# A change to a kernel

A Trainium2 kernel in raw Bass. Each change is traced through the code before it is run; then its result is given, and at the end why.

## The inputs

From the reference program:

~~~python
D_MODEL = 1024
BATCH = 1
SEQ = 256
DEPTH = 1
N_ATTN_HEADS = 8
HEAD_DIM = 64
D_ATTN = N_ATTN_HEADS * HEAD_DIM
MOBA_BLOCK = 256
MOBA_TOPK = 3
Q_CHUNK = 16
N_BUCKETS = 32
MAX_EXACT = N_BUCKETS // 2
MAX_DISTANCE = 128
D_LRU = D_MODEL // 2
N_LRU_BLOCKS = 8
LRU_BLOCK = D_LRU // N_LRU_BLOCKS
LRU_CONV_W = 4
LRU_C = 8.0
D_MIX = D_ATTN + D_LRU
D_IN_PROJ = 3 * D_ATTN + 2 * D_LRU
D_FF = 2816
FFN_CONV_W = 3
RMS_EPS = 1e-6
DEPTH_2 = 2
GRID_W = 64
NA_HEADS = 16
NA_HEAD_DIM = D_MODEL // NA_HEADS
NA_WIN_H = 8
NA_WIN_W = 16
MLA_HEADS = 16
MLA_Q_LORA = D_MODEL // 4
MLA_KV_LORA = D_MODEL // 8
MLA_NOPE = 64
MLA_ROPE = 32
MLA_V = 64
ROPE_THETA = 10000.0
Q_BLOCK = 128
FFN_DIM = 2816
N_EXPERTS = 8
TOP_K = 2
EXPERT_DIM = 1792
NORM_EPS = 1e-6
_drawn_inputs = setup_inputs
def setup_inputs(seed=0):
    out = dict(first_inputs(seed))
    for name, value in second_inputs(seed + 1).items():
        if name != "x":
            out[name + "_2"] = value
    return out
def setup_inputs(seed=0):
    import zlib
    import numpy as np
    out = dict(_drawn_inputs(seed))
    spreads = {}
    factors = {'b_r': 8.0,
     'b_i': 8.0,
     'b_conv_ffn': 3.061,
     'b_ada_2': 3.505,
     'na_rpb_2': 8.0,
     'mla_q_norm_2': 8.0,
     'mla_w_uq_2': 3.033,
     'mla_kv_norm_2': 8.0,
     'final_norm_2': 5.568}
    for name, (base, spread) in spreads.items():
        noise = np.random.default_rng([zlib.crc32(name.encode()), seed]).standard_normal(out[name].shape)
        drawn = base * np.exp(spread * noise) if base else spread * noise
        out[name] = __import__('jax').numpy.asarray(drawn.astype(out[name].dtype))
    for name, factor in factors.items():
        out[name] = (out[name] * factor).astype(out[name].dtype)
    return out
~~~

## The kernel

This version passes the check below. Parts that the changes do not touch are left out, as marked.

~~~python
import math
from contextlib import ExitStack
import numpy as np
import concourse.bass as bass
from concourse import mybir
F32 = mybir.dt.float32
F32R = mybir.dt.float32r
I32 = mybir.dt.int32
ALU = mybir.AluOpType
ACT = mybir.ActivationFunctionType
AXX = mybir.AxisListType.X
P = 128
S = 256
NT = S // P
D = 1024
KT = D // P
# ... lines 17 to 29 left out
GW = 64
GR = S // GW
RPB_H, RPB_W = 15, 31
# ... lines 33 to 35 left out
NE = 8
# ... lines 37 to 40 left out
PASS_CHUNKS = 24
NEG = -1.0e30
CHUNK = 2048
NRAW, NSPLIT, NADA = 4, 2, 2
MOE_RAW, MOE_SPLIT = NRAW + NADA, NSPLIT + 1
# ... lines 46 to 57 left out
W_MLO = W_UKV + 1
W_MOE = W_MLO + 4
# ... lines 60 to 88 left out
C_ID, C_IOTA, C_TRI, C_ONE = 0, 128, 256, 384
C_NAM = 512
C_COS = C_NAM + GW
C_SIN = C_COS + 32
C_LT = C_SIN + 32
C_EID = C_LT + 64
C_HOT = C_EID + 8
C_ALL = C_HOT + S
def shape_constants():
# ... lines 98 to 104 left out
    first = np.clip(col - 8, 0, GW - 16)
# ... lines 106 to 121 left out
STAGES = [0, 1, 2, 3, 4, "m", 5]
TILES_OF = {s: 3 if s == "m" else KT for s in STAGES}
# ... lines 124 to 126 left out
TURNED0 = before(lambda s: NT * ((TILES_OF[s] + 3) // 4))
# ... lines 128 to 130 left out
XN0 = {s: NT * n for n, s in enumerate(STAGES)}
# ... lines 132 to 140 left out
class ExpertChunk:
    def __init__(self, base, reg=None, per=0):
        assert per % MOE_RAW == 0 and per % MOE_SPLIT == 0
        self.n = base if reg is None else base + reg * per
        at, part = base % MOE_RAW, base % MOE_SPLIT
# ... lines 146 to 153 left out
class Chain:
    def __init__(self, eng, sem):
        self.eng, self.sem, self.n = eng, sem, 0
    def count(self):
        return self.n
    def mark(self, ins):
        ins.then_inc(self.sem, 1)
        self.n += 1
        return self.count()
    def after(self, mark):
        self.eng.wait_ge(self.sem, mark)
    def link(self, ins):
        self.after(self.mark(ins))
def blocks(nc, a, out):
    ctx = ExitStack()
    with ctx:
# ... lines 170 to 183 left out
        def sem(name):
            if name not in sems:
                sems[name] = ctx.enter_context(nc.semaphore(name))
            return sems[name]
# ... lines 188 to 194 left out
        xn = at("xn", NT * D, offset=xn_at).rearrange("p (t n) -> p t n", t=NT)
# ... lines 196 to 199 left out
        ahi, alo = (f.rearrange("p (k s) -> p k s", k=KT) for f in (ahi_flat, alo_flat))
# ... lines 201 to 209 left out
        cst = at("cst", C_ALL)
# ... lines 211 to 214 left out
        def u(name, cols, dt=F32, parts=P):
            o = here[0]
            here[0] += (cols * 4 + 31) // 32 * 32
            assert here[0] <= nc.sbuf_usable_end, (name, here[0], nc.sbuf_usable_end)
            return at(name, cols, dt, offset=o, parts=parts)
# ... lines 220 to 251 left out
        HB = H2 // 2
# ... lines 253 to 267 left out
        xhi = u("xhi", NT * D, F32R).rearrange("p (t n) -> p t n", t=NT)
        xlo = at("xlo", NT * D, F32R, offset=xn_at).rearrange("p (t n) -> p t n", t=NT)
# ... lines 270 to 273 left out
        dchi, dclo = u("dchi", D, F32R), u("dclo", D, F32R)
        y = u("y", NT * D).rearrange("p (t n) -> p t n", t=NT)
        pick = u("pick", NT * P, F32R).rearrange("p (t s) -> p t s", t=NT)
# ... lines 277 to 286 stand in the diff
        eidi = u("eidi", 16, I32)
        core = {1: core1, 2: core2, 3: core3}
        ps = ctx.enter_context(nc.psum_tensor("ps", [P, 8, 512], F32))
        ident = cst[:, C_ID:C_ID + P]
        ones = cst[:, C_ONE:C_ONE + P]
# ... lines 292 to 296 left out
        sume = small[:, 40:72].rearrange("p (h t) -> p h t", t=NT)
        rsum = small[:, 72:104].rearrange("p (h t) -> p h t", t=NT)
        nmx = small[:, 104:136].rearrange("p (h t) -> p h t", t=NT)
# ... lines 300 to 359 left out
        moe_in = [sem(f"moe_in{s}") for s in range(MOE_RAW)]
# ... lines 361 to 372 left out
        def _(sp):
# ... lines 374 to 379 left out
            def load_expert(c, src, reg=None, per=0):
# ... lines 381 to 383 left out
                elif ck.first_use:
                    sp.wait_ge(lo_done, 2 * (W_MOE + c - NRAW + 1))
                else:
                    sp.wait_ge(moe_lo, ck.n + 1)
                    if reg is not None:
                        sp.sem_inc(sem("sync_step"), 1)
                k, n = expert_shape(c)
                sp.dma_start(view(raws[ck.slot], k, n), src).then_inc(moe_in[ck.slot], 16)
            def load_ada(layer, j):
                g = layer * ADA_CHUNKS + j
                sp.wait_ge(ada_used, g + 1)
                part, k = j // KT, j % KT
# ... lines 396 to 418 left out
            sp.dma_start(cst, a["consts"]).then_inc(sem("cst_in"), 16)
# ... lines 420 to 425 left out
            def load_bias2(hb, r):
                for i in range(GR):
                    rp = a["na_rpb_2"]
                    first = (hb * HB * RPB_H + i + 7 - r) * RPB_W + 15 - (GW - 1)
# ... lines 430 to 445 left out
            for c in range(at_, W_MOE):
# ... lines 447 to 449 left out
            def expert_chunk(c, e):
                if c < 16:
                    j, part, half = c // 4, c % 4 // 2, c % 2
                    return gu[:, bass.ds(e, 1), 4 * half:4 * half + 4, part * ED + j * EC:part * ED + (j + 1) * EC]\
# ... lines 454 to 460 stand in the diff
            sp.wait_ge(sem("roped"), 1)
# ... lines 462 to 473 stand in the diff
            sp.wait_ge(sem("result"), NT)
            sp.dma_start(out[0].rearrange("(t p) n -> p t n", p=P), xn).then_inc(sem("stored"), 16)
            sp.wait_ge(sem("stored"), 16)
        @block.tensor
        def _(pe):
# ... lines 479 to 495 left out
            def rows_block(c, k, k_tiles, width, at_k, first, last, bhi, blo, t, mine):
                ck = Chunk(c)
                h, l = (view(w[ck.half], k_tiles, width) for w in (whi, wlo))
                tok = slice(t * P, t * P + P)
# ... lines 500 to 514 left out
            def transposes(s, tiles=KT, between=None):
                for t in range(NT):
                    pe.wait_ge(sem("xn_ready"), XN0[s] + t + 1)
                    for k in range(tiles):
                        m = pe.transpose(ps[:, TURN_BANK[s] + 2 * t + k // 4, k % 4 * P:(k % 4 + 1) * P],
                                         xn[:, t, k * P:(k + 1) * P], ident)
                        if k in (3, tiles - 1):
                            m.then_inc(sem("turned"), 1)
# ... lines 523 to 558 left out
            def sum_columns(layer, parts, bank, n0=0):
                pe.wait_ge(ada_used, NADA + ADA_CHUNKS * layer + KT * (max(parts) // 2 + 1))
# ... lines 561 to 567 left out
            def sum_gate(layer, g, bank):
                part = 2 + 3 * g
# ... lines 570 to 694 left out
            for c in range(2):
                if c == 1:
                    pe.wait_ge(sem("gate_read1"), 2)
# ... lines 698 to 703 left out
            def mla_columns(h):
                if h >= 2:
                    pe.wait_ge(sem("a_qkT"), h - 1)
                for w, src in enumerate((qtok, ktok)):
                    for t in range(NT):
                        m = pe.transpose(ps[0:QKW, 6 + h % 2, w * S + t * P:w * S + (t + 1) * P],
                                         src[:, t, h, :], ident)
# ... lines 711 to 714 left out
            output_projection(W_MLO, KT, ahi, alo, 4)
            transposes(5)
            pe.wait_ge(sem("router_ready"), 1)
# ... lines 718 to 739 stand in the diff
                return ck
            def gather(count):
                pe.wait_ge(sem("pick_ready"), count)
                for t in range(NT):
                    for part in (xhi, xlo):
                        for n in range(2):
# ... lines 746 to 753 stand in the diff
            def combine(t):
                for n in range(2):
                    for d in (dchi, dclo):
                        m = pe.matmul(ps[:, 6 + n, :], pickT[:, t * P:(t + 1) * P], d[:, n * 512:(n + 1) * 512],
                                      start=(d is dchi), stop=(d is dclo))
                m.then_inc(sem("combined"), 1)
            def turn_gated(q):
# ... lines 761 to 769 stand in the diff
                for j in range(4):
                    if j >= 2:
                        pe.wait_ge(sem("ge_ready"), (j + 3) + 4 * p)
                    elif j == 0:
                        pe.wait_ge(sem("gc_ready"), 4 + 4 * p)
                    for part in range(2):
                        for half in range(2):
                            ck = begin_expert(4 * j + 2 * part + half, p)
# ... lines 778 to 829 left out
        def _(act):
            def split(c, halves=(0, 1)):
# ... lines 832 to 834 left out
                for q in halves:
                    if c >= NSPLIT:
                        act.wait_ge(mm_done, 2 * (c - NSPLIT) + (q + 1 if same else 2))
                    act.activation(part_of(whi[ck.half], c, q), part_of(raws[ck.slot], c, q), ACT.Copy).then_inc(hi_done, 1)
            def split_expert(c, reg=None, per=0):
                ck = ExpertChunk(c, reg, per)
                act.wait_ge(moe_in[ck.slot], 16 * ck.loads)
                if ck.first_half and ck.half >= NSPLIT:
                    act.wait_ge(sem("logits"), 1)
                elif ck.first_half:
                    act.wait_ge(mm_done, 2 * (W_MOE + c - NSPLIT + 1))
                else:
                    act.wait_ge(moe_mm, ck.n - (MOE_SPLIT - 1))
                k, n = expert_shape(c)
                act.activation(whi[ck.half][:, 0:k * n], raws[ck.slot][:, 0:k * n], ACT.Copy).then_inc(moe_hi, 1)
            def square(s, t, src, n=D):
                act.activation(xn[:, t, 0:n], src, ACT.Square, accum_out=ss[:, t:t + 1]).then_inc(sem("sum_squares"), 1)
                act.wait_ge(sem("sum_squares"), SQUARED[s, t])
                act.activation(std[:, t:t + 1], ss[:, t:t + 1], ACT.Sqrt, scale=1.0 / n, bias=epsc).then_inc(sem("std"), 1)
            def sqrt_table():
                act.activation(small[:, 1:2], epsc, ACT.Sqrt)
            def modulate(s, t, k0, k1, scale, shift=None):
                for k in range(k0, k1):
                    src = ps[:, TURN_BANK[s] + 2 * t + k // 4, k % 4 * P:(k % 4 + 1) * P]
                    m = act.activation(hm[:, k, t * P:(t + 1) * P], src, ACT.Identity, scale=scale[:, k:k + 1],
                                       bias=shift[:, k:k + 1] if shift is not None else 0.0)
# ... lines 861 to 866 stand in the diff
                if last:
                    act.wait_ge(sem("tile_done"), s)
                    square(f"r{s - 1}", 0, ps[:, 4:6, :].rearrange("p b n -> p (b n)"))
                if s:
                    first(0)
                    first(1)
                    act.wait_ge(sem("x_ready"), NT * (s - 1) + 1)
                else:
                    act.wait_ge(sem("x_in"), 16)
                square(s, 0, x[:, 0])
                if last:
                    act.wait_ge(mm_done, 2 * last)
                    square(f"r{s - 1}", 1, ps[:, 6:8, :].rearrange("p b n -> p (b n)"))
# ... lines 880 to 885 stand in the diff
                    second(0)
                    act.wait_ge(sem("x_ready"), NT * (s - 1) + 2)
                    square(s, 1, x[:, 1])
                else:
# ... lines 890 to 895 stand in the diff
                modulate(s, 1, 4, 6, scale, shift)
                act.wait_ge(sem("low_mod"), LOW0[s] + 3)
                high(2, 4, slice(P, S))
                modulate(s, 1, 6, KT, scale, shift)
                for n in range(2):
                    act.wait_ge(sem("high_mod"), HIGH0[s] + 2 + n)
                    high(4 + 2 * n, 6 + 2 * n)
                if s:
                    second(1)
                else:
                    first(1)
                    second(0)
                    second(1)
# ... lines 909 to 918 left out
            act.dma_start(gvec, a["g_post_mix"][0:1, :].broadcast_to([P, D])).then_inc(sem("gvec_in"), 16)
# ... lines 920 to 924 left out
            for c in range(10):
                split(c + 2)
                if c == 1:
# ... lines 928 to 930 left out
                    act.activation(lamw[:, 1], lamw[:, 0], ACT.Exp, scale=-1.0).then_inc(sem("lam_exp"), 1)
# ... lines 932 to 940 left out
                if c in (5, 6):
# ... lines 942 to 944 left out
                    for k in range(LT):
                        m = act.activation(dst[:, k], ps[:, 2 * g + k // 2, k % 2 * S:(k % 2 + 1) * S], ACT.Sigmoid,
                                           bias=vec(name)[:, k:k + 1])
# ... lines 948 to 953 left out
                if c == 8:
                    act.wait_ge(sem("tanh_a"), LT)
                    for k in range(LT):
                        act.activation(lru[2][:, k], lru[2][:, k], ACT.Exp, scale=sp8[:, k:k + 1]).then_inc(sem("exp_a"), 1)
# ... lines 958 to 976 left out
                act.activation(o, i, ACT.Gelu_apprx_tanh if c < 4 else ACT.Copy).then_inc(sem("in_free"), 1)
            act.wait_ge(sem("lru_v"), 1)
            act.activation(lru[4], lru[4], ACT.Sqrt).then_inc(sem("lru_sqrt"), 1)
            def attention(n, scale, side=None):
                heads, causal, seg = attention_plan(n)
                biased = n != 3
                for i in range(-1 if side else 0, heads + 5):
                    if side and 0 <= i + 1 < heads:
                        side(i + 1)
                    if 0 <= i < heads:
# ... lines 987 to 989 left out
                        for s, (qt, col, w) in enumerate(seg):
                            src = core[n][0][:, i % 2, col:col + w] if biased else ps[:, i % 2, col:col + w]
                            m = act.activation(core[n][1][:, i % 3, col:col + w], src, ACT.Exp,
                                               scale=1.0 if biased else scale,
                                               bias=(mx if biased else nmx)[:, i, qt:qt + 1],
                                               accum_out=sume[:, i, qt:qt + 1])
# ... lines 996 to 1009 left out
                    if 0 <= h < heads and h % 2 == 1:
                        j = h // 2
                        act.wait_ge(sem("a_pv"), HEADS0[n] + h + 1)
                        act.activation(ahi[:, j], ps[:, 4 + j % 2, 0:S], ACT.Copy).then_inc(sem("a_ohi"), 1)
# ... lines 1014 to 1021 left out
            for k in range(LT):
                act.wait_ge(sem("lru_out"), k + 1)
                act.activation(ahi[:, LT + k], lru[0][:, k], ACT.Copy).then_inc(sem("lru_hi"), 1)
            sh_a, sc_a, sh_f, sc_f = (mod[:, n * KT:(n + 1) * KT] for n in range(4))
            down(W_OUT, 4)
            norm(1, halves(W_UP), halves(W_UP + 1), vec("g_pre_ffn"))
            act.dma_start(gvec, a["g_post_ffn"][0:1, :].broadcast_to([P, D])).then_inc(sem("gvec_in"), 16)
# ... lines 1029 to 1037 left out
            def gated_hi(j, stage):
                act.wait_ge(sem(f"pr_ready{stage}"), j + 2)
                act.activation(ghi[:, 2 * j:2 * j + 2, :], pr, ACT.Copy).then_inc(sem(f"pr_hi{stage}"), 1)
# ... lines 1041 to 1066 left out
            for c in range(12):
# ... lines 1068 to 1078 left out
                act.activation(o, i, ACT.Copy).then_inc(sem("qkv2_free"), 1)
# ... lines 1080 to 1091 left out
            for t in range(NT):
                for w, (c0, n) in enumerate(((0, QL), (QL, KVL))):
                    act.activation(xn[:, t, 512 + c0:512 + c0 + n], xn[:, t, c0:c0 + n], ACT.Square,
                                   accum_out=ssm[:, 2 * w + t:2 * w + t + 1]).then_inc(sem("act_ssm"), 1)
            act.wait_ge(sem("act_ssm"), 4)
            act.activation(stm[:, 0:2], ssm[:, 0:2], ACT.Sqrt, scale=1.0 / QL, bias=epsc).then_inc(sem("stdm"), 1)
            act.activation(stm[:, 2:4], ssm[:, 2:4], ACT.Sqrt, scale=1.0 / KVL, bias=epsc).then_inc(sem("stdm"), 1)
# ... lines 1099 to 1112 left out
            for t in range(NT):
                for n in range(4):
                    m = act.activation(ktok[:, t, 4 * n:4 * n + 4, 0:HD],
                                       ps[:, 4 * t + n, :].rearrange("p (h d) -> p h d", d=2 * HD)[:, :, 0:HD], ACT.Copy)
            m.then_inc(sem("k_rows"), 1)
            split(W_MLO + 1)
            def mla_columns(h):
                act.wait_ge(sem("a_qkmm"), h + 1)
# ... lines 1121 to 1139 stand in the diff
                for k in range(4, KT):
                    m = act.activation(hc[:, k], ps[:, 7, (k - 4) * P:(k - 3) * P], ACT.Identity,
                                       scale=sc_f[:, k:k + 1], bias=sh_f[:, k:k + 1])
                m.then_inc(sem("hc_high"), 1)
            def gathered_hi(count):
                act.wait_ge(sem("hc_f32"), count)
                act.activation(hchi[:, 0:4], hc[:, 0:4], ACT.Copy).then_inc(sem("hc_hi"), 1)
                act.wait_ge(sem("hc_high"), count)
                act.activation(hchi[:, 4:KT], hc[:, 4:KT], ACT.Copy).then_inc(sem("hc_hi"), 1)
            def turned_hi(q, p):
                act.wait_ge(sem("ge_turned"), (5 + q) + 4 * p)
# ... lines 1151 to 1160 stand in the diff
                    if c in (3, 7, 11, 15):
                        j = c // 4
                        act.wait_ge(moe_mm, (c + 1) + PASS_CHUNKS * p)
                        act.wait_ge(sem("ge_ready"), (j + 3) + 4 * p)
                        act.activation(sg[:, j % 2], ps[:, 2 * j % 4, 0:EC], ACT.Silu).then_inc(sem("sg_ready"), 1)
                    if c == 12:
                        act.wait_ge(sem("pick_turned"), 1 + p)
                        act.activation(pickT, ps[:, 6, 0:S], ACT.Copy).then_inc(sem("pickT_ready"), 1)
# ... lines 1169 to 1180 left out
                    if c == PASS_CHUNKS - 1:
                        act.wait_ge(moe_mm, PASS_CHUNKS + PASS_CHUNKS * p)
                        act.activation(dchi, ps[:, 4:6, :].rearrange("p b n -> p (b n)"), ACT.Copy).then_inc(sem("dc_hi"), 1)
# ... lines 1184 to 1188 left out
        def _(ve):
            own = Chain(ve, sem("ve_own"))
            def split(c, halves=(0, 1)):
                ck = Chunk(c)
                for q in halves:
                    ve.wait_ge(hi_done, 2 * c + q + 1)
                    ve.tensor_tensor(part_of(wlo[ck.half], c, q), part_of(raws[ck.slot], c, q),
                                     part_of(whi[ck.half], c, q).bitcast(F32), ALU.subtract).then_inc(lo_done, 1)
            def split_expert(c, reg=None, per=0):
                ck = ExpertChunk(c, reg, per)
                ve.wait_ge(moe_hi, ck.n + 1)
                k, n = expert_shape(c)
                ve.tensor_tensor(wlo[ck.half][:, 0:k * n], raws[ck.slot][:, 0:k * n],
                                 whi[ck.half][:, 0:k * n].bitcast(F32), ALU.subtract).then_inc(moe_lo, 1)
# ... lines 1203 to 1205 left out
            def normed(s, t):
                root(s, t)
                ve.tensor_scalar(xn[:, t], x[:, t], rstd[:, t:t + 1], None, ALU.mult).then_inc(sem("xn_ready"), 1)
            def modulated(o, src, k, scale, shift):
                if shift is None:
                    return ve.tensor_scalar(o, src, scale[:, k:k + 1], None, ALU.mult)
                return ve.tensor_scalar(o, src, scale[:, k:k + 1], shift[:, k:k + 1], ALU.mult, ALU.add)
            def modulate(s, t, k0, k1, scale, shift=None):
                for k in range(k0, k1):
                    src = ps[:, TURN_BANK[s] + 2 * t + k // 4, k % 4 * P:(k % 4 + 1) * P]
                    m = modulated(hm[:, k, t * P:(t + 1) * P], src, k, scale, shift)
# ... lines 1217 to 1222 stand in the diff
                    first(0)
                    normed(s, 0)
                    if s < 3:
                        first(1)
                    residual(1)
                else:
                    normed(0, 0)
                    normed(0, 1)
                ve.wait_ge(sem("turned"), TURNED0[s] + 1)
                modulate(s, 0, 0, 4, scale, shift)
                if s:
                    normed(s, 1)
                else:
                    first(0)
                ve.wait_ge(sem("aT_hi"), HI0[s] + 1)
                own.mark(low(0, 4, slice(0, P)))
                if between:
                    between()
                ve.wait_ge(sem("turned"), TURNED0[s] + 3)
                modulate(s, 1, 0, 2, scale, shift)
                modulate(s, 1, 2, 4, scale, shift)
                for n in range(2):
                    ve.wait_ge(sem("aT_hi"), HI0[s] + 2 + n)
                    low(2 * n, 2 * n + 2, slice(P, S)).then_inc(sem("aT_ready"), 1)
                for n in range(2, 4):
                    ve.wait_ge(sem("aT_hi"), HI0[s] + 2 + n)
                    low(2 * n, 2 * n + 2).then_inc(sem("aT_ready"), 1)
                if not 0 < s < 3:
                    first(1)
                second(0)
                second(1)
            def halves(c):
                return lambda q: split(c, (q,))
            def modulate_part(layer, j):
                g = layer * ADA_CHUNKS + j
                part, k = j // KT, j % KT
# ... lines 1259 to 1268 left out
            ve.sem_inc(ada_used, NADA)
            ve.sem_inc(moe_lo, MOE_RAW)
            ve.sem_inc(sem("pr_ready1"), 1)
            ve.sem_inc(sem("pr_ready3"), 1)
            ve.sem_inc(sem("gu_free1"), 2)
            ve.sem_inc(sem("gu_free3"), 2)
# ... lines 1275 to 1285 left out
            ve.sem_inc(sem("tbl_ready"), 1)
            ve.sem_inc(sem("rel_read"), 1)
            ve.wait_ge(sem("wri_dma"), 64)
            ve.sem_inc(sem("wri_in"), 1)
# ... lines 1290 to 1305 left out
            for c in range(10):
                split(c + 2)
                if c < 2:
# ... lines 1309 to 1320 left out
                    ve.sem_inc(sem("in_free"), 1)
# ... lines 1322 to 1330 left out
            def shifts(layer, parts, bank, count, n0=0):
                ve.wait_ge(sem(f"mod_sum{layer}"), count)
# ... lines 1333 to 1339 left out
                ve.sem_inc(sem(f"mod_read{layer}"), 1)
            def attention(n, scale, bias=None, late=None, also=None):
                heads, causal, seg = attention_plan(n)
                for i in range(heads + 5):
# ... lines 1344 to 1370 left out
                    if 0 <= h < heads:
                        ve.wait_ge(sem("a_exp"), HEADS0[n] + h + 1)
                        ve.reciprocal(rsum[:, h, :], sume[:, h, :]).then_inc(sem("a_rsum"), 1)
# ... lines 1374 to 1395 left out
            ve.sem_inc(sem("mix_ready"), 1)
            def residual_norm(s):
                def residual(t):
# ... lines 1399 to 1403 left out
                    ve.tensor_tensor(x[:, t], x[:, t], xn[:, t], ALU.add).then_inc(sem("x_ready"), 1)
                return residual
            def residual_gate(s, first):
                gate = gate_row[(s - 2) // 2][(s - 2) % 2]
                def residual(t):
                    if t == 0:
                        ve.wait_ge(sem("tile_done"), s + 1)
                    else:
                        ve.wait_ge(mm_done, 2 * first)
                    o = ps[:, 4 + 2 * t:6 + 2 * t, :].rearrange("p b n -> p (b n)")
                    own.link(ve.tensor_tensor(xn[:, t], o, gate, ALU.mult))
                    ve.tensor_tensor(x[:, t], x[:, t], xn[:, t], ALU.add).then_inc(sem("x_ready"), 1)
                return residual
# ... lines 1417 to 1431 left out
            sh_a, sc_a, sh_f, sc_f = (mod[:, n * KT:(n + 1) * KT] for n in range(4))
            norm(1, halves(W_UP), halves(W_UP + 1), vec("g_pre_ffn"), None, residual_norm(0))
            def taps(j):
# ... lines 1435 to 1445 left out
                ve.sem_inc(sem("conv_done"), 1)
                ve.sem_inc(sem("gu_free1"), 1)
            def product(j, stage):
                if stage == 1:
                    ve.wait_ge(sem("gelu_done"), j + 1)
                    other = cv[:, 1]
                else:
                    ve.wait_ge(sem("silu_done"), j + 1)
                    ve.wait_ge(mm_done, 2 * (W_GU + 2 * j + 2))
                    other = ps[:, 2 * (j % 2) + 1, :].rearrange("p (f s) -> p f s", f=2)
                if j:
                    ve.wait_ge(sem(f"gT_ready{stage}"), j)
                ve.tensor_tensor(pr, cv[:, 0], other, ALU.mult).then_inc(sem(f"pr_ready{stage}"), 1)
                if stage == 3:
                    ve.wait_ge(sem("pr_ready3"), j + 2)
                    ve.sem_inc(sem("gu_free3"), 1)
# ... lines 1462 to 1502 left out
            ve.sem_inc(sem("mix_ready2"), 1)
            ve.wait_ge(sem("mix_ready2"), 1)
            ve.sem_inc(sem("ada_free1"), 1)
# ... lines 1506 to 1524 left out
            for t in range(NT):
                own.mark(ve.tensor_scalar(xn[:, t, 0:QL], xn[:, t, 0:QL], rsm[:, t:t + 1], None, ALU.mult))
                ve.tensor_scalar(xn[:, t, QL:QL + KVL], xn[:, t, QL:QL + KVL], rsm[:, 2 + t:3 + t], None, ALU.mult)\
                    .then_inc(sem("xn_ready"), 1)
            own.after(own.count())
            lora = vecs[:, VEC["q_norm"][3]:VEC["q_norm"][3] + 3]
            ve.wait_ge(sem("turned"), TURNED0["m"] + NT)
# ... lines 1532 to 1556 left out
            ve.sem_inc(sem("roped"), 1)
            for t in range(NT):
                k_rope = qtok[:, t, H2:NH3, HD:QKW].broadcast_to([P, H2, ROPE])
                own.mark(ve.tensor_copy(ktok[:, t, :, HD:QKW], k_rope))
            own.after(own.count())
            ve.wait_ge(sem("k_rows"), 1)
            for t in range(NT):
                for n in range(4):
                    own.mark(ve.tensor_copy(v3[:, t, n * 256:(n + 1) * 256].rearrange("p (h d) -> p h d", d=HD),
                                            ps[:, 4 * t + n, :].rearrange("p (h d) -> p h d", d=2 * HD)[:, :, HD:2 * HD]))
# ... lines 1567 to 1572 stand in the diff
            own.link(ve.memset(y, 0.0))
            for buffer in (dchi, dclo, pickT):
                own.mark(ve.tensor_copy(buffer, y[:, 0, 0:buffer.shape[-1]]))
            own.mark(ve.memset(wcol, 0.0))
# ... lines 1577 to 1633 stand in the diff
            own.link(ve.tensor_copy(eidf[:, 0:NE], cst[:, C_EID:C_EID + NE]))
            for j in range(3):
                own.mark(ve.scalar_tensor_tensor(which[:, j], order, float(j), over, ALU.is_equal, ALU.mult))
            own.link(ve.tensor_scalar(tmp2, place, -float(P), None, ALU.add))
            part = [P, 3, NE]
            for t in range(NT):
                for n, src in enumerate((tmp2, wts)):
                    own.mark(ve.tensor_tensor(mine[:, n, t], which, src[:, t:t + 1, :].broadcast_to(part), ALU.mult))
            own.mark(ve.tensor_tensor(ids, which, cst[:, C_EID:C_EID + NE].rearrange("p (o e) -> p o e", o=1).broadcast_to(part), ALU.mult))
            own.after(own.count())
            own.mark(ve.tensor_reduce(places_, mine[:, 0], AXX, ALU.add))
            own.mark(ve.tensor_reduce(wcol[:, :, 1 + NE:4 + NE], mine[:, 1], AXX, ALU.add))
            own.mark(ve.tensor_reduce(eidf[:, NE:NE + 3], ids, AXX, ALU.add))
            own.after(own.count())
            own.link(ve.tensor_scalar(posn[:, :, NE:NE + 3], places_, -1.0, None, ALU.add))
# ... lines 1649 to 1656 stand in the diff
                m.then_inc(sem("hc_f32"), 1)
            def gathered_lo(half, n):
                k = slice(4 * half, 4 * half + 4)
                ve.wait_ge(sem("hc_hi"), n)
                ve.tensor_tensor(hclo[:, k], hc[:, k], hchi[:, k].bitcast(F32), ALU.subtract).then_inc(sem("hc_ready"), 1)
            def add_y(t, col):
                for n in range(2):
                    o = y[:, t, n * 512:(n + 1) * 512]
                    m = ve.scalar_tensor_tensor(o, ps[:, 6 + n, :], wcol[:, t, bass.ds(col, 1)], o, ALU.mult, ALU.add)
                m.then_inc(sem("y_added"), 1)
            for name in ("ge_turned", "ge_ready", "gc_ready"):
# ... lines 1668 to 1677 stand in the diff
                ve.tensor_tensor(gclo[:, 4 * q:4 * q + n].rearrange("p k s -> p (k s)"), ps[:, q, 0:n * P],
                                 gchi[:, 4 * q:4 * q + n].rearrange("p k s -> p (k s)").bitcast(F32), ALU.subtract)\
                    .then_inc(sem("gc_ready"), 1)
            ve.wait_ge(sem("experts_known"), 1)
            passes = number_of_passes(ve)
            with ve.Fori(0, passes) as p:
                for c in range(PASS_CHUNKS):
# ... lines 1685 to 1718 left out
            for t in range(NT):
                own.link(ve.tensor_tensor(y[:, t], y[:, t], gate_row[1][1], ALU.mult))
                ve.tensor_tensor(x[:, t], x[:, t], y[:, t], ALU.add).then_inc(sem("x_final"), 1)
# ... lines 1722 to 1727 left out
        def _(po):
            def attention(n):
                heads, causal, seg = attention_plan(n)
                for h in range(heads):
                    po.wait_ge(sem("a_rsum"), HEADS0[n] + h + 1)
                    for qt, col, w in seg:
                        v = core[n][1][:, h % 3, col:col + w]
                        m = po.tensor_scalar(v, v, rsum[:, h, qt:qt + 1], 1.0, ALU.mult, ALU.mult)
                    m.then_inc(sem("a_norm"), 1)
            attention(1)
            for hb in range(2):
                po.wait_ge(sem(f"bias2_in{hb}"), 16 * GR * GR)
                mask = cst[:, C_NAM:C_NAM + GW].rearrange("p (o j) -> p o j", o=1).broadcast_to([P, NT * GR, GW])
                for h in range(HB):
# ... lines 1742 to 1754 stand in the diff
    "c": _rows("c_2", 8),
    "g_pre_mix": _rows("g_pre_mix", 8),
    "g_pre_ffn": _rows("g_pre_ffn", 8),
# ... lines 1758 to 1786 left out
~~~

## The check

Each version is built for the chip and then run in the instruction-level simulator with its race detector on. The run must end, and the outputs must be finite and agree with the reference within bounds. A version can fail by a data race, a semaphore race, a deadlock, NaN or inf, wrong values, a read of memory that it has not written, or a refusal by the build. The simulator fills memory that was never written with NaN and refuses most reads of bytes that still belong to an earlier tile.

## Change 1, to the kernel above

~~~diff
--- before.py
+++ after.py
@@ -277,10 +277,8 @@
         pickT = u("pickT", S, F32R)
         rw = u("rw", 32 * NE).rearrange("p (r n) -> p r n", r=32)
         rtr = u("rtr", KT * NE)
-        rthi = u("rthi", KT * NE, F32R).rearrange("p (k e) -> p k e", k=KT)
-        rtlo = u("rtlo", KT * NE, F32R).rearrange("p (k e) -> p k e", k=KT)
+        rt16 = u("rt16", KT * 2 * NE, F32R).rearrange("p (k e) -> p k e", k=KT)
         cmp_ = u("cmp", 4 * NT * NE * NE)
-        lgT = u("lgT", S, parts=NE)
         posn = u("posn", NT * 12).rearrange("p (t n) -> p t n", t=NT)
         wcol = u("wcol", NT * 12).rearrange("p (t n) -> p t n", t=NT)
         eidf = u("eidf", 16)
@@ -454,7 +452,7 @@
                         .rearrange("p e k n -> p (e k) n")
                 k0 = 2 * (c - 16) if c < 22 else 12 + c - 22
                 return dn[:, bass.ds(e, 1), k0:k0 + expert_shape(c)[0], :].rearrange("p e k n -> p (e k) n")
-            for c in range(MOE_SPLIT):
+            for c in range(MOE_RAW):
                 load_expert(c, expert_chunk(c, 0))
             sp.wait_ge(sem("experts_known"), 1)
             sp.wait_ge(lo_done, 2 * W_MOE)
@@ -462,12 +460,12 @@
             passes = number_of_passes(sp)
             with sp.Fori(0, passes) as p:
                 e = sp.value_load(eidi[0:1, bass.ds(p, 1)], min_val=0, max_val=NE - 1)
-                for c in range(MOE_SPLIT, PASS_CHUNKS):
+                for c in range(MOE_RAW, PASS_CHUNKS):
                     load_expert(c, expert_chunk(c, e), p, PASS_CHUNKS)
                 e2 = sp.value_load(eidi[0:1, bass.ds(p + 1, 1)], min_val=0, max_val=NE - 1)
-                for c in range(MOE_SPLIT):
+                for c in range(MOE_RAW):
                     load_expert(PASS_CHUNKS + c, expert_chunk(c, e2), p, PASS_CHUNKS)
-            for c in range(MOE_SPLIT):
+            for c in range(MOE_RAW):
                 ck = ExpertChunk(c, passes, PASS_CHUNKS)
                 sp.wait_ge(moe_in[ck.slot], 16 * ck.loads)
                 sp.sem_inc(sem("sync_step"), 1)
@@ -718,22 +716,22 @@
             for k in range(KT):
                 if k % 2 == 0:
                     pe.wait_ge(sem("aT_ready"), AT0[5] + k // 2 + 1)
-                pe.matmul(ps[0:NE, 6, 0:S], rthi[:, k], ahi[:, k], start=(k == 0), stop=False)
-                pe.matmul(ps[0:NE, 6, 0:S], rtlo[:, k], ahi[:, k], start=False, stop=False)
-                m = pe.matmul(ps[0:NE, 6, 0:S], rthi[:, k], alo[:, k], start=False, stop=(k == KT - 1))
-            m.then_inc(sem("logits"), 1)
-            pe.wait_ge(sem("logits_read"), 1)
-            for t in range(NT):
-                m = pe.transpose(ps[:, 4, t * NE:(t + 1) * NE], lgT[:, t * P:(t + 1) * P], ident[0:NE, 0:NE])
+                for t in range(NT):
+                    tok = slice(t * P, t * P + P)
+                    o = ps[:, 4 + t, 0:2 * NE]
+                    if k < KT - 1:
+                        pe.matmul(o, ahi[:, k, tok], rt16[:, k], start=(k == 0), stop=False)
+                    m = pe.matmul(o[:, 0:NE], alo[:, k, tok], rt16[:, k, 0:NE], start=False, stop=False)
+                    if k == KT - 1:
+                        m = pe.matmul(o, ahi[:, k, tok], rt16[:, k], start=False, stop=True)
             m.then_inc(sem("logits"), 1)
             pe.wait_ge(sem("chosen"), 1)
-            sel = [rw[:, 8 + t, :] for t in range(NT)]
+            sel = rw[:, 8:10, :].rearrange("p t e -> p (t e)")
             tri = cst[:, C_TRI:C_TRI + P]
-            pe.matmul(ps[:, 5, 0:NE], tri, sel[0], start=True, stop=True)
-            pe.matmul(ps[:, 5, NE:2 * NE], tri, sel[1], start=True, stop=False)
-            pe.matmul(ps[:, 5, NE:2 * NE], ones, sel[0], start=False, stop=True)
-            pe.matmul(ps[:, 5, 2 * NE:3 * NE], ones, sel[0], start=True, stop=False)
-            pe.matmul(ps[:, 5, 2 * NE:3 * NE], ones, sel[1], start=False, stop=True).then_inc(sem("places"), 1)
+            pe.matmul(ps[:, 5, 0:NE], tri, sel[:, 0:NE], start=True, stop=True)
+            pe.matmul(ps[:, 5, NE:2 * NE], tri, sel[:, NE:2 * NE], start=True, stop=False)
+            pe.matmul(ps[:, 5, NE:2 * NE], ones, sel[:, 0:NE], start=False, stop=True).then_inc(sem("places"), 1)
+            pe.matmul(ps[:, 4, 0:2 * NE], ones, sel, start=True, stop=True).then_inc(sem("totals"), 1)
             def begin_expert(c, p):
                 ck = ExpertChunk(c, p, PASS_CHUNKS)
                 pe.wait_ge(moe_lo, ck.n + 1 + MOE_RAW)
@@ -746,8 +744,20 @@
                             m = pe.matmul(ps[:, 6 + n, :], pick[:, t, :], part[:, t, n * 512:(n + 1) * 512],
                                           start=(t == 0 and part is xhi), stop=(t == NT - 1 and part is xlo))
                 m.then_inc(sem("gathered"), 1)
+            def gather_turned():
+                pe.wait_ge(sem("pick_ready"), 1)
+                for k in range(KT):
+                    for part in (xhi, xlo):
+                        if part is xlo and k == 0:
+                            pe.wait_ge(sem("x_lo"), NT)
+                        for t in range(NT):
+                            m = pe.matmul(ps[:, 6 + k // 4, k % 4 * P:(k % 4 + 1) * P], part[:, t, k * P:(k + 1) * P],
+                                          pick[:, t, :], start=(t == 0 and part is xhi), stop=(t == NT - 1 and part is xlo))
+                    if k == 3:
+                        m.then_inc(sem("gathered_first"), 1)
+                m.then_inc(sem("gathered_turned"), 1)
             def turn_gathered(count):
-                pe.wait_ge(sem("rows_copied"), count)
+                pe.wait_ge(sem("rows_copied"), count - 1)
                 for k in range(KT):
                     m = pe.transpose(ps[:, 6 + k // 4, k % 4 * P:(k % 4 + 1) * P], hrow[:, k * P:(k + 1) * P], ident)
                 m.then_inc(sem("gathered_turned"), 1)
@@ -761,9 +771,7 @@
                 for k in range(4 * q, min(4 * q + 4, ET)):
                     m = pe.transpose(ps[:, q, (k - 4 * q) * P:(k - 4 * q + 1) * P], ge[:, k * P:(k + 1) * P], ident)
                 m.then_inc(sem("ge_turned"), 1)
-            pe.wait_ge(sem("x_lo"), 1)
-            gather(1)
-            turn_gathered(1)
+            gather_turned()
             pe.wait_ge(sem("experts_known"), 1)
             passes = number_of_passes(pe)
             with pe.Fori(0, passes) as p:
@@ -861,6 +869,9 @@
                 m.then_inc(sem("high_mod"), 1)
             def high(k0, k1, tok=slice(0, S)):
                 act.activation(ahi[:, k0:k1, tok], hm[:, k0:k1, tok], ACT.Copy).then_inc(sem("aT_hi"), 1)
+            def row_hi(t):
+                act.wait_ge(sem("xn_ready"), XN0[5] + t + 1)
+                act.activation(xhi[:, t], xn[:, t], ACT.Copy).then_inc(sem("x_hi"), 1)
             def norm(s, first, second, scale, shift=None):
                 last = {1: W_UP, 2: W_QKV}.get(s)
                 sqrt_table()
@@ -880,6 +891,8 @@
                 if s == 0:
                     square(s, 1, x[:, 1])
                     act.wait_ge(sem("vecs_ready"), 1)
+                if s == 5:
+                    row_hi(0)
                 act.wait_ge(sem("turned"), TURNED0[s] + 2)
                 modulate(s, 0, 4, KT, scale, shift)
                 if s:
@@ -890,6 +903,8 @@
                     first(0)
                 act.wait_ge(sem("low_mod"), LOW0[s] + 1)
                 high(0, 4, slice(0, P))
+                if s == 5:
+                    row_hi(1)
                 act.wait_ge(sem("low_mod"), LOW0[s] + 2)
                 high(0, 2, slice(P, S))
                 act.wait_ge(sem("turned"), TURNED0[s] + 4)
@@ -1121,19 +1136,18 @@
                 if h >= 2:
                     act.wait_ge(sem("a_score"), HEADS0[3] + h - 1)
                 act.activation(qkT[0:QKW, h % 2], ps[0:QKW, 6 + h % 2, :], ACT.Copy).then_inc(sem("a_qkT"), 1)
+            act.wait_ge(sem("router_in"), 1)
+            act.activation(rt16[:, :, 0:NE], rtr.rearrange("p (k e) -> p k e", k=KT), ACT.Copy).then_inc(sem("router_hi"), 1)
             attention(3, QKW ** -0.5, side=mla_columns)
             for c in range(2, 4):
                 split(W_MLO + c)
             norm(5, lambda q: None if q else split_expert(0), lambda q: split_expert(1) if q else None, sc_f, sh_f)
-            act.wait_ge(sem("router_in"), 1)
-            act.activation(rthi.rearrange("p k e -> p (k e)"), rtr, ACT.Copy).then_inc(sem("router_hi"), 1)
-            act.activation(xhi.rearrange("p t n -> p (t n)"), xn.rearrange("p t n -> p (t n)"), ACT.Copy).then_inc(sem("x_hi"), 1)
+            act.wait_ge(sem("logits"), 1)
             for t in range(NT):
                 act.wait_ge(sem("router_max"), 1)
-                act.activation(rw[:, t, :], ps[:, 4, t * NE:(t + 1) * NE], ACT.Exp, bias=nmx[:, 0, t:t + 1],
-                               accum_out=sume[:, 0, t:t + 1]).then_inc(sem("router_exp"), 1)
+                act.activation(rw[:, t, :], rw[:, 16 + t, :], ACT.Exp, bias=nmx[:, 0, t:t + 1]).then_inc(sem("router_exp"), 1)
             def gathered_rows(count):
-                act.wait_ge(sem("gathered"), count)
+                act.wait_ge(sem("gathered"), count - 1)
                 act.activation(hrow, ps[:, 6:8, :].rearrange("p b n -> p (b n)"), ACT.Copy).then_inc(sem("rows_copied"), 1)
             def gathered(count):
                 act.wait_ge(sem("gathered_turned"), count)
@@ -1151,10 +1165,9 @@
                 n = min(4, ET - 4 * q)
                 act.activation(gchi[:, 4 * q:4 * q + n].rearrange("p k s -> p (k s)"), ps[:, q, 0:n * P], ACT.Copy)\
                     .then_inc(sem("gc_hi"), 1)
-            gathered_rows(1)
             gathered(1)
+            gathered_hi(1)
             split_expert(2)
-            gathered_hi(1)
             act.wait_ge(sem("experts_known"), 1)
             with act.Fori(0, number_of_passes(act)) as p:
                 for c in range(PASS_CHUNKS):
@@ -1217,6 +1230,10 @@
                 m.then_inc(sem("low_mod"), 1)
             def low(k0, k1, tok=slice(0, S)):
                 return ve.tensor_tensor(alo[:, k0:k1, tok], hm[:, k0:k1, tok], ahi[:, k0:k1, tok].bitcast(F32), ALU.subtract)
+            def row_lo(t):
+                ve.wait_ge(sem("x_hi"), t + 1)
+                ve.wait_ge(sem("turned"), TURNED0[5] + 2 * t + 2)
+                ve.tensor_tensor(xlo[:, t], xn[:, t], xhi[:, t].bitcast(F32), ALU.subtract).then_inc(sem("x_lo"), 1)
             def norm(s, first, second, scale, shift=None, residual=None, between=None):
                 if s:
                     residual(0)
@@ -1567,6 +1584,9 @@
             own.after(own.count())
             ve.sem_inc(sem("ktok_ready"), 1)
             split(W_MLO + 1)
+            ve.wait_ge(sem("router_hi"), 1)
+            ve.tensor_tensor(rt16[:, :, NE:2 * NE], rtr.rearrange("p (k e) -> p k e", k=KT), rt16[:, :, 0:NE].bitcast(F32),
+                             ALU.subtract).then_inc(sem("router_ready"), 1)
             attention(3, QKW ** -0.5)
             ve.wait_ge(sem("a_out"), (HEADS0[3] + H2) // 2)
             ve.sem_inc(sem("mix_ready3"), 1)
@@ -1577,57 +1597,54 @@
             own.link(ve.memset(posn, -1.0))
             for c in range(2, 4):
                 split(W_MLO + c)
-            norm(5, lambda q: None if q else split_expert(0), lambda q: split_expert(1) if q else None, sc_f, sh_f,
-                 residual_gate(4, W_MOE))
-            ve.wait_ge(sem("router_hi"), 1)
-            ve.tensor_tensor(rtlo.rearrange("p k e -> p (k e)"), rtr, rthi.rearrange("p k e -> p (k e)").bitcast(F32),
-                             ALU.subtract).then_inc(sem("router_ready"), 1)
-            ve.wait_ge(sem("x_hi"), 1)
-            ve.tensor_tensor(xlo, xn, xhi.bitcast(F32), ALU.subtract).then_inc(sem("x_lo"), 1)
+            norm(5, lambda q: None, lambda q: None, sc_f, sh_f, residual_gate(4, W_MOE), lambda: row_lo(0))
+            row_lo(1)
             ve.wait_ge(sem("logits"), 1)
-            ve.tensor_copy(lgT, ps[0:NE, 6, 0:S]).then_inc(sem("logits_read"), 1)
-            ve.wait_ge(sem("logits"), 2)
-            lg = ps[:, 4, 0:2 * NE].rearrange("p (t e) -> p t e", t=NT)
-            ve.tensor_reduce(nmx[:, 0, :], lg, AXX, ALU.max, negate=True).then_inc(sem("router_max"), 1)
-            ve.wait_ge(sem("router_exp"), NT)
-            own.link(ve.reciprocal(rsum[:, 0, :], sume[:, 0, :]))
+            lg = ps[:, 4:6, 0:2 * NE].rearrange("p t (two e) -> p t two e", two=2)
+            logit = rw[:, 16:18, :]
+            own.link(ve.tensor_copy(rw[:, 18:20, :], lg[:, :, 1]))
+            own.link(ve.tensor_tensor(logit, lg[:, :, 0], rw[:, 18:20, :], ALU.add))
+            ve.tensor_reduce(nmx[:, 0, :], logit, AXX, ALU.max, negate=True).then_inc(sem("router_max"), 1)
             full = [P, NT, NE]
             full4 = [P, NT, NE, NE]
-            pr8 = rw[:, 2:4, :]
-            own.link(ve.tensor_tensor(pr8, rw[:, 0:2, :], rsum[:, 0, :].rearrange("p (t o) -> p t o", o=1).broadcast_to(full), ALU.mult))
             c4 = cmp_.rearrange("p (r t e f) -> p r t e f", r=4, t=NT, e=NE)
-            other = pr8.rearrange("p t (o e) -> p t o e", o=1).broadcast_to(full4)
-            this = pr8.rearrange("p t (e o) -> p t e o", o=1).broadcast_to(full4)
+            other = logit.rearrange("p t (o e) -> p t o e", o=1).broadcast_to(full4)
+            this = logit.rearrange("p t (e o) -> p t e o", o=1).broadcast_to(full4)
             lt = cst[:, C_LT:C_LT + 64].rearrange("p (e f) -> p e f", e=NE)
-            for t in range(NT):
-                own.mark(ve.tensor_tensor(c4[:, 0, t], other[:, t], this[:, t], ALU.is_gt))
-                own.link(ve.tensor_tensor(c4[:, 1, t], other[:, t], this[:, t], ALU.is_equal))
-                own.link(ve.tensor_tensor(c4[:, 2, t], c4[:, 1, t], lt, ALU.mult))
-                own.link(ve.tensor_tensor(c4[:, 3, t], c4[:, 0, t], c4[:, 2, t], ALU.add))
+            lt2 = cst[:, C_LT:C_LT + 64].rearrange("p (o e f) -> p o e f", o=1, e=NE).broadcast_to(full4)
+            own.mark(ve.tensor_tensor(c4[:, 1], other, this, ALU.is_equal))
+            own.mark(ve.tensor_tensor(c4[:, 0], other, this, ALU.is_gt))
+            own.after(own.count())
+            own.link(ve.tensor_tensor(c4[:, 2], c4[:, 1], lt2, ALU.mult))
+            own.link(ve.tensor_tensor(c4[:, 3], c4[:, 0], c4[:, 2], ALU.add))
             rank, chosen, wts = rw[:, 4:6, :], rw[:, 8:10, :], rw[:, 10:12, :]
             own.link(ve.tensor_reduce(rank, c4[:, 3], AXX, ALU.add))
             ve.tensor_scalar(chosen, rank, 1.5, None, ALU.is_lt).then_inc(sem("chosen"), 1)
             ve.wait_ge(sem("chosen"), 1)
-            own.link(ve.tensor_tensor(wts, pr8, chosen, ALU.mult))
+            ve.wait_ge(sem("router_exp"), NT)
+            own.link(ve.tensor_tensor(wts, rw[:, 0:2, :], chosen, ALU.mult))
             own.link(ve.tensor_reduce(rsum[:, 1, :], wts, AXX, ALU.add))
             own.link(ve.reciprocal(rsum[:, 2, :], rsum[:, 1, :]))
-            own.link(ve.tensor_tensor(wts, wts, rsum[:, 2, :].rearrange("p (t o) -> p t o", o=1).broadcast_to(full), ALU.mult))
             ve.wait_ge(sem("places"), 1)
             place = rw[:, 12:14, :]
             pl = ps[:, 5, 0:2 * NE].rearrange("p (t e) -> p t e", t=NT)
             own.link(ve.scalar_tensor_tensor(place, pl, 1.0, chosen, ALU.add, ALU.mult))
             own.link(ve.tensor_scalar(posn[:, :, 0:NE], place, -1.0, None, ALU.add))
-            own.link(ve.tensor_copy(wcol[:, :, 1:1 + NE], wts))
             def make_pick(col):
                 for t in range(NT):
                     m = ve.tensor_scalar(pick[:, t], cst[:, C_IOTA:C_IOTA + P], posn[:, t, bass.ds(col, 1)], None, ALU.is_equal)
                 m.then_inc(sem("pick_ready"), 1)
             make_pick(0)
+            own.link(ve.tensor_tensor(wts, wts, rsum[:, 2, :].rearrange("p (t o) -> p t o", o=1).broadcast_to(full), ALU.mult))
+            own.link(ve.tensor_copy(wcol[:, :, 1:1 + NE], wts))
             over, order, tmp2 = rw[:, 14, :], rw[:, 15, :], rw[:, 18:20, :]
             which, ids = rw[:, 21:24, :], rw[:, 24:27, :]
             mine = cmp_[:, 256:256 + 12 * NE].rearrange("p (n t j e) -> p n t j e", n=2, t=NT, j=3)
             places_ = rw[:, 27, 0:6].rearrange("p (t j) -> p t j", t=NT)
-            own.link(ve.tensor_scalar(over, ps[:, 5, 2 * NE:3 * NE], 128.5, None, ALU.is_gt))
+            ve.wait_ge(sem("totals"), 1)
+            own.link(ve.tensor_copy(rw[:, 20, :], ps[:, 4, 0:NE]))
+            own.link(ve.tensor_tensor(over, ps[:, 4, NE:2 * NE], rw[:, 20, :], ALU.add))
+            own.link(ve.tensor_scalar(over, over, 128.5, None, ALU.is_gt))
             own.link(ve.tensor_tensor(c4[:, 0, 0], lt, over.rearrange("p (o e) -> p o e", o=1).broadcast_to([P, NE, NE]), ALU.mult))
             own.link(ve.tensor_reduce(order, c4[:, 0, 0], AXX, ALU.add))
             own.link(ve.memset(eidf, 0.0))
@@ -1649,8 +1666,11 @@
             own.link(ve.tensor_reduce(rw[:, 20, 0:1], over, AXX, ALU.add))
             own.link(ve.tensor_scalar(eidf[:, N_PASS:N_PASS + 1], rw[:, 20, 0:1], float(NE), None, ALU.add))
             ve.tensor_copy(eidi, eidf).then_inc(sem("experts_known"), 1)
-            def gathered(count):
-                ve.wait_ge(sem("gathered_turned"), count)
+            def gathered(count, first=False):
+                if first:
+                    ve.wait_ge(sem("gathered_first"), 1)
+                else:
+                    ve.wait_ge(sem("gathered_turned"), count)
                 for k in range(4):
                     m = ve.tensor_scalar(hc[:, k], ps[:, 6, k * P:(k + 1) * P], sc_f[:, k:k + 1], sh_f[:, k:k + 1],
                                          ALU.mult, ALU.add)
@@ -1668,10 +1688,12 @@
                 ve.sem_inc(sem(name), 4)
             ve.sem_inc(sem("dc_ready"), 1)
             ve.sem_inc(sem("pickT_ready"), 1)
-            split_expert(2)
-            gathered(1)
+            gathered(1, True)
+            split_expert(0)
             gathered_lo(0, 1)
             gathered_lo(1, 2)
+            split_expert(1)
+            split_expert(2)
             def turned_lo(q, p):
                 ve.wait_ge(sem("gc_hi"), (q + 1) + 4 * p)
                 n = min(4, ET - 4 * q)
@@ -1742,13 +1764,14 @@
                     v = bias2[hb][:, h].rearrange("p t (i j) -> p (t i) j", j=GW)
                     po.tensor_tensor(v, v, mask, ALU.add).then_inc(sem("bias2_masked"), 1)
             attention(2)
+            po.wait_ge(sem("gate_read1"), 2)
+            po.dma_start(rtr.rearrange("p (k e) -> p k e", k=KT), a["moe_w_router_2"][0].rearrange("(k p) e -> p k e", p=P))\
+                .then_inc(sem("router_dma"), 16)
+            po.wait_ge(sem("router_dma"), 16)
+            po.sem_inc(sem("router_in"), 1)
             attention(3)
             po.wait_ge(sem("mix_ready3"), 1)
-            po.dma_start(rtr.rearrange("p (k e) -> p k e", k=KT), a["moe_w_router_2"][0].rearrange("(k p) e -> p k e", p=P))\
-                .then_inc(sem("router_dma"), 16)
             po.dma_start(final_scale, a["final_norm_2"].rearrange("(o n) -> o n", o=1).broadcast_to([P, D])).then_inc(sem("final_in"), 16)
-            po.wait_ge(sem("router_dma"), 16)
-            po.sem_inc(sem("router_in"), 1)
 def _rows(name, rows):
     return lambda a: a[name][0].rearrange("(r c) -> r c", c=P)[0:rows]
 VEC_SRC = {
~~~

### Trace

1. The hunks in order.
- Allocation: `rthi`/`rtlo` (256 B each) become `rt16` (8·16·4 = 512 B); `lgT` (1024 B) goes; `posn`, `wcol`, `eidf`, `eidi` move down.
- Sync queue: prologue, loop and tail use `MOE_RAW` = 6 chunks instead of 3.
- PE router: tokens are stationary, with outputs in banks 4 and 5, columns 0:16. One `logits` increment; `totals` is new, in bank 4.
- PE: `gather_turned` writes banks 6 and 7, with `gathered_first`; `turn_gathered` waits `count - 1`.
- ACT: `row_hi(t)` inside norm 5, the router split before attention 3, exp from SBUF, a new order of gathered steps.
- VE: `row_lo(t)`, an earlier `router_ready`, new logits, ranks, weights and totals, expert splits after the gather.
- Pool: the `rtr` DMA moves before `attention(3)`, behind `gate_read1`.

2. Space. Router buffers change by 512 − 512 − 1024 B, so the total falls. The hardware limit cannot be reached by this hunk.

3. Expert loads. Is there a cycle or a wrong count? Chunk 6 waits `moe_lo` ≥ 24p+7. VE starts the semaphore at 6, so one split frees chunk 0's slot. Chunk 12 at p=0 waits 13, seven splits, hence chunk 6 is consumed. The last preload, base 29, waits 30, which is 24 splits, so chunk 23 is consumed; every load up to 23 is already issued. No cycle. The tail waits on all six slots, so no DMA is left open. For the prologue, chunk 3 under the `first_use` branch waits `lo_done` ≥ 2·(W_MOE−4+4) = 2·W_MOE, which is reachable. That formula for chunks 4 and 5 would exceed the ordinary chunks, but a branch stands before `elif`; its condition and the `first_use` definition are left out. This stays open and is not a finding.

4. Early router load. Pool waits `gate_read1` ≥ 2, issues the DMA, waits 16, then increments `router_in`. PE has the same `gate_read1` wait before its MLA columns, so the value is reached before attention 3. ACT waits `router_in`, writes `rt16[:, :, 0:NE]`, increments `router_hi`; VE then writes columns 8:16 and increments `router_ready`. Each stands before that engine's `attention(3)`, and Pool performs the load before its own. No cycle. Could `rtr` and `rt16` lie over bytes still read by attention 3? The overlay's start and the core-3 layout are left out. The chosen `gate_read1` wait names an earlier owner, but the overlap cannot be summed.

5. In-place `xlo`. `xlo` lies at `xn_at`, so `row_lo(0)` destroys `xn[:, 0]`. Its readers are the transposes and `row_hi(0)`. It waits `x_hi` ≥ 1 and `turned` ≥ base+2; transposes increment at k=3 and k=7, so tile 0 is finished at +2 and tile 1 at +4. `row_lo(1)` waits exactly 2 and +4. The write by `normed` is ordered before the VE read through `xn_ready`, ACT and `x_hi`. Closed.

6. Deadlock inside norm 5? ACT `row_hi(0)` needs `normed(5,0)`, which needs only `square(5,0)`, already issued. ACT then reaches `square(5,1)`; VE issues `residual(1)`, then `normed(5,1)`, before it waits `aT_hi`. ACT issues `high(0,4)`, then `row_hi(1)`, whose `xn_ready` is already on its way. VE's `between` needs `x_hi` 1, issued before `high(0,4)`. Closed.

7. Router matmuls. Banks 4 and 5 held the output of tile 0; `residual(0)` reads it before `normed(5,0)`, and PE waits `xn_ready` in `transposes(5)`. At k=0, `start=True` covers all 16 columns, then `alo` adds to 0:8. At k=7 `alo` comes first and the full-width `stop=True` last. Each t has its own bank, so no `start` clears another group, as the Trainium skill's PSUM page on zero regions requires. Left columns sum ahi·hi + alo·hi, right columns ahi·lo: the same three products as before.

8. VE reads: `tensor_copy` takes the right half to `rw` rows 18:20, then the add has one PSUM input. The same form serves `over`. This respects the PSUM page's limit of one PSUM tensor for VectorE. ACT reads rows 16 and 17 after `router_max`, whose VE input was linked. PE rewrites bank 5 and bank 4 only after `chosen`, after both PSUM reads. `totals` shares no bank with `places`.

9. Comparisons now span [P,2,8,8]. `other` has free steps (8, 0, 1), three dimensions; the Trainium skill describes the tensor_tensor layout as three 3-D patterns, and operands as carrying up to four pairs. Three free dimensions with the partitions apart appear to fit, though the page does not say whether partitions count. `c4[:,0]` and `c4[:,1]` are marked and awaited before row 2 reads them.

10. Weights. Exponentials times `chosen`, divided by their sum: the softmax denominator cancels, and logits rank as probabilities do. `wts` is normalised before `wcol` and `mine` read it. `over` is all tokens' count: ones times both tiles, added. Rows 18:20 are reused as `tmp2` only later.

11. `gather_turned`. lhsT = x rows by dims, rhs = pick, so the result is dims by slots, what the transpose gave. The first matmul reads `xhi` with no `x_hi` wait; `pick_ready` comes from VE after `row_lo(1)` had waited `x_hi` 2. `xlo` waits `x_lo` 2. At k=3 `gathered_first` frees bank 6 for VE while PE writes bank 7; at `gathered_turned` ACT reads bank 7. Different banks, no collision.

12. Loop counts: `gathered` and `rows_copied` each lose one increment, and both waits become `count - 1`; `gathered_turned` keeps its first increment. `hc_f32`, `hc_high`, `hc_hi` are unchanged. VE `split_expert(0)` waits `moe_hi` 1, given in ACT norm 5; split 1 likewise. ACT issues `gathered_hi(1)` before split 2, and VE does `gathered_lo` before its own split 2. ACT split 2 waits `logits` 1, the only value now produced. No cycle.

13. Weighing. Nothing printed fails. The riskiest new access is `row_lo` over `xn`, closed by `ve.wait_ge(sem("turned"), TURNED0[5] + 2 * t + 2)` together with the `x_hi` wait. The remaining risks are the unseen overlay under `rtr`/`rt16` during attention 3 (a race) and the unseen prologue branch for chunks 4 and 5 (a hang). The forecast is that the version passes.

Verdict before the run: it passes the check (chance of passing: 77 in 100).

### Result

The version passed the check. It also gave the right result on a Trainium2 chip.

## Why change 1 passed

A near version failed with a data race:

~~~text
RaceCondition: Single-core race (core 0)
READ(cmp_123) without proper synchronization with prior op WRITE(cmp_123) which is DVE instruction #796, but this READ is only synchronized with DVE instructions through #794.
Prior Instruction I-9837 : DVE TensorTensor out=[dt.float32@cmp_123_set+128:[[512, 128], [1, 128]]] in=[dt.float32@rw_120_set+128:[[256, 128], [8, 2], [0, 8], [1, 8]], dt.float32@rw_120_set+128:[[256, 128], [1, 16], [0, 8]]] op=AluOpType.is_equal  update:S[ve_own]++1
[cut]
~~~

From that version to this one:

~~~diff
--- before.py
+++ after.py
@@ -1615,4 +1615,5 @@
             own.mark(ve.tensor_tensor(c4[:, 1], other, this, ALU.is_equal))
             own.mark(ve.tensor_tensor(c4[:, 0], other, this, ALU.is_gt))
+            own.after(own.count())
             own.link(ve.tensor_tensor(c4[:, 2], c4[:, 1], lt2, ALU.mult))
             own.link(ve.tensor_tensor(c4[:, 3], c4[:, 0], c4[:, 2], ALU.add))
~~~

The easiest place to break is the rank comparison. The change replaces a per-tile loop, in which the `own.link` on `is_equal` followed the marked `is_gt` and so waited for both. Now both comparisons only use `own.mark`, which increments `ve_own` without waiting. The next instruction reads `c4[:, 1]`. `own.link` around that multiply cannot protect it, because its wait comes after the instruction is issued.

`own.after(own.count())` supplies the wait. The count includes both marks, so it covers `c4[:, 1]` for the multiply and `c4[:, 0]` for the add.

The near version lacks only this line. Its message names an `is_equal` write at `cmp_123_set+128`. With 2·8·8 = 128 elements per `c4` row, that is `c4[:, 1]`. The write is DVE #796, while the read is synchronized only through #794. The reading instruction is cut from the message; it is likely the multiply into `c4[:, 2]`.

The message supplies the deciding rule: program order on VectorE does not order a read after a write. The Trainium skill's VectorE page agrees that a same-engine read-after-write needs care, but it measured that one intervening DVE op removes the stale read. Here `is_gt` intervenes, so harm on a chip from the near version is unproven and not run.

The trace in hindsight. The forecast was right. Step 9 decided it: `c4[:,0]` and `c4[:,1]` are "marked and awaited before row 2 reads them". It closed this in one sentence without quoting `own.after(own.count())`, and step 13 ranked `row_lo` over `xn` as riskier. Recounting agrees: chunk 6 waits 24p+7, base 29 waits 30, and tile transposes finish at +2 and +4.

Steps 3 and 4 rested on left-out lines. The simulator pass settles for this check that chunks 4 and 5 do not hang in the prologue and that the early `rtr`/`rt16` writes do not race with attention 3. It also settles step 9's "appear to fit": the build accepted the operand with three free dimensions.

To carry over. When per-tile Vector instructions are merged and a waiting `link` becomes a `mark`, check that a wait covering each marked write stands before its first reader; a `link` around the reader waits too late.
